# A change to a kernel

A Trainium2 kernel in raw Bass. Each change is traced through the code before it is run; then its result is given, and at the end why.

## The inputs

From the reference program:

~~~python
D_MODEL = 2048
BATCH = 1
SEQ = 256
DEPTH = 1
DEC_BATCH = 8
DEC_SEQ = 8
PAST_LEN = 2048
PAGE_SIZE = 128
MIX_WIDTH = D_MODEL
POOL_WIDTH = MIX_WIDTH // 2
POOL_WINDOWS = (2, 4, 8, 16)
POOL_GROUPS = len(POOL_WINDOWS)
POOL_GROUP_DIM = POOL_WIDTH // POOL_GROUPS
POOL_CACHE = max(POOL_WINDOWS) - 1
HG_WIDTH = MIX_WIDTH - POOL_WIDTH
HG_HEAD_DIM = 128
HG_HEADS = HG_WIDTH // HG_HEAD_DIM
CHUNK = 16
D_FF = ((8 * D_MODEL // 3 + 255) // 256) * 256
IN_COLS = POOL_WIDTH + 4 * HG_WIDTH
EPS = 1e-6
kernel_name = "hybrid_pool_hgrn2_decode_step"
_drawn_inputs = setup_inputs
def setup_inputs(seed: int = 0) -> dict:
    key = jax.random.key(seed)
    ks = jax.random.split(key, 20)
    nrm = lambda k, s, sc: jax.random.normal(k, s, jnp.float32) * sc
    return {
        "x_prompt": nrm(ks[0], (BATCH, SEQ, D_MODEL), 1.0),
        "x_sample": nrm(ks[1], (DEC_BATCH, DEC_SEQ, D_MODEL), 1.0),
        "cache_pool": nrm(ks[2], (DEPTH, DEC_BATCH, POOL_CACHE, POOL_WIDTH), 1.0),
        "state_hgrn": nrm(ks[3], (DEPTH, DEC_BATCH, HG_HEADS, HG_HEAD_DIM, HG_HEAD_DIM), 0.3),
        "lb_param": nrm(ks[4], (DEPTH + 1, HG_WIDTH), 0.1),
        "norm1": 1.0 + nrm(ks[5], (DEPTH, D_MODEL), 0.02),
        "w_in": nrm(ks[6], (DEPTH, D_MODEL, IN_COLS), D_MODEL ** -0.5),
        "w_pool": nrm(ks[7], (DEPTH, POOL_GROUPS, POOL_GROUP_DIM, POOL_GROUP_DIM), POOL_GROUP_DIM ** -0.5),
        "pool_scale": 1.0 + nrm(ks[8], (DEPTH, POOL_WIDTH), 0.02),
        "hg_norm": 1.0 + nrm(ks[9], (DEPTH, HG_WIDTH), 0.02),
        "w_o": nrm(ks[10], (DEPTH, MIX_WIDTH, D_MODEL), MIX_WIDTH ** -0.5),
        "norm2": 1.0 + nrm(ks[11], (DEPTH, D_MODEL), 0.02),
        "w_gate": nrm(ks[12], (DEPTH, D_MODEL, D_FF), D_MODEL ** -0.5),
        "w_up": nrm(ks[13], (DEPTH, D_MODEL, D_FF), D_MODEL ** -0.5),
        "w_down": nrm(ks[14], (DEPTH, D_FF, D_MODEL), D_FF ** -0.5),
        "norm_f": 1.0 + nrm(ks[15], (D_MODEL,), 0.02),
    }
def setup_inputs(seed=0):
    import zlib
    import numpy as np
    out = dict(_drawn_inputs(seed))
    spreads = {}
    factors = {'pool_scale': 5.481, 'hg_norm': 7.692, 'norm2': 4.665, 'norm_f': 2.739}
    for name, (base, spread) in spreads.items():
        noise = np.random.default_rng([zlib.crc32(name.encode()), seed]).standard_normal(out[name].shape)
        drawn = base * np.exp(spread * noise) if base else spread * noise
        out[name] = __import__('jax').numpy.asarray(drawn.astype(out[name].dtype))
    for name, factor in factors.items():
        out[name] = (out[name] * factor).astype(out[name].dtype)
    return out
~~~

## The kernel

This version passes the check below. Parts that the changes do not touch are left out, as marked.

~~~python
from contextlib import ExitStack
import concourse.bass as bass
from concourse import mybir
F32 = mybir.dt.float32
F32R = mybir.dt.float32r
BF16 = mybir.dt.bfloat16
U32 = mybir.dt.uint32
ALU = mybir.AluOpType
ACT = mybir.ActivationFunctionType
MUL, ADD, SUB = ALU.mult, ALU.add, ALU.subtract
P = 128
D = 2048
KD = D // P
HD = D // 2
TP, NB, TS = 256, 8, 8
NS = NB * TS
HB, HS = NB // 2, NS // 2
N = TP + NS
CH = 128
NC = TP // CH
PW = 1024
# ... lines 22 to 25 left out
HEADS = 8
# ... lines 27 to 31 left out
LP, LS = 7, 3
PARAMS = (("norm1", KD), ("norm2", KD), ("norm_f", KD), ("lb_param", 2 * HEADS),
          ("pool_scale", PW // P), ("hg_norm", HEADS))
C_ID = 0
# ... lines 36 to 39 left out
C_IC = C_BM + NB // 2
C_END = C_IC + NG * 16
# ... lines 42 to 51 stand in the diff
def constant_table(np):
# ... lines 53 to 70 left out
def hybrid_kernel(nc, x_prompt, x_sample, cache_pool, state_hgrn, lb_param, norm1, w_in, w_pool, pool_scale,
# ... lines 72 to 77 left out
    win_v, wo_v = by_rows(w_in[0]), by_rows(w_o[0])
    wg_v, wu_v, wd_v = by_rows(w_gate[0]), by_rows(w_up[0]), by_rows(w_down[0])
    ctx = ExitStack()
    with ctx:
        def keep(name, shape, dt=F32):
            return ctx.enter_context(nc.sbuf_tensor(name, shape, dt))
        def region(stack, tensors):
            return [stack.enter_context(nc.sbuf_tensor(n, s, d)) for n, s, d in tensors]
# ... lines 86 to 88 left out
        def sem(name):
            return ctx.enter_context(nc.semaphore(name))
# ... lines 91 to 101 left out
        ones = keep("ones_mat", [P, P])
        meanc = keep("mean_cols", [P, 2])
# ... lines 104 to 109 stand in the diff
        bp_hi = keep("mp_hi", [P, HEADS, N], F32R)
        bp_lo = keep("mp_lo", [P, HEADS, N], F32R)
# ... lines 112 to 114 left out
        bh_hi = keep("mh_hi", [P, HEADS, N], F32R)
        bh_lo = keep("mh_lo", [P, HEADS, N], F32R)
        xt, = passing([("xt", [P, 3, D], F32)])
# ... lines 118 to 120 left out
        with ExitStack() as st:
            region(st, [("pad_ffn", [P, 10 * N], F32)])
# ... lines 123 to 129 stand in the diff
        km = region(early, [(f"km{l}", [P, CH], F32) for l in range(LP)])
        ks = [kx0[:, TP:N]] + [t[:, :] for t in region(early, [(f"ks{l}", [P, NS], F32) for l in range(1, LS + 1)])]
        junk, = passing([("junk", [P, 1024], BF16)])
        UW = CACHE + TP + NB * (CACHE + TS)
        uu, wa, wb, pooled, tails = passing([
# ... lines 135 to 141 stand in the diff
        k3, v3 = region(late, [("k3", [3 * HS, 2, P], F32R), ("v3", [3 * HS, 2, P], F32R)])
# ... lines 143 to 150 stand in the diff
        zb, (SA, SB, SC, TV, TK, OT) = bank[:2], bank[2:]
        ident = cst[:, C_ID:C_ID + P]
        def pcol(name, i):
            at = 0
            for n, r in PARAMS:
                if n == name:
                    return par[:, bass.ds(i + at, 1)]
                at += r
        raw_loaded = [sem("raw_loaded0"), sem("raw_loaded1")]
        hi_ready, lo_ready, piece_used, unit_read = (sem(n) for n in ("hi_ready", "lo_ready", "piece_used", "unit_read"))
# ... lines 161 to 164 left out
        fill_done, par_t, par_ready, lb_max, lb_exp, lb_ready = (
            sem(n) for n in ("fill_done", "par_t", "par_ready", "lb_max", "lb_exp", "lb_ready"))
        dve_link, newton_step = sem("dve_link"), sem("newton_step")
        ss_ready, rms_std, rms_diag, rms_bcast, rms_ready, stat_mm = (
            sem(n) for n in ("ss_ready", "rms_std", "rms_diag", "rms_bcast", "rms_ready", "stat_mm"))
        xt_t, xres_act, ahi_ready, alo_ready = (
            sem(n) for n in ("xt_t", "xres_act", "ahi_ready", "alo_ready"))
        t_ones, tails_ready, sc_zero, acc_zero, pad_zero, cache_tr, cache_in, win_step, win_ready, fix_ready, pooled_ready = (
            sem(n) for n in ("t_ones", "tails_ready", "sc_zero", "acc_zero", "pad_zero", "cache_tr", "cache_in", "win_step", "win_ready", "fix_ready",
# ... lines 174 to 192 stand in the diff
        x2_scaled, x2_sq, x2_acc, last_sq, y_tr, y_copied, y_rec, y_scaled_a, y_scaled_v = (
            sem(n) for n in ("x2_scaled", "x2_sq", "x2_acc", "last_sq", "y_tr", "y_copied", "y_rec", "y_scaled_a",
                             "y_scaled_v"))
        block = ctx.enter_context(nc.Block())
        def after(eng, semaphore, value):
            if not isinstance(value, int) or value > 0:
                eng.wait_ge(semaphore, value)
# ... lines 200 to 204 left out
        HALF = ((0, 8), (8, 16))
# ... lines 206 to 208 left out
        def blocks_of(ap, level, n):
            return ap[:, 0:n].rearrange("p (m a j) -> p m a j", a=2, j=2 ** level)
        def times(level, n, lo, t0=0):
            m, m0 = n // 2 ** (level + 1), t0 // 2 ** (level + 1)
            return tl[level][:, m0:m0 + m, lo:lo + 2].unsqueeze(3).to_broadcast([P, m, 2, 2 ** level])
# ... lines 214 to 235 left out
        def _(sp):
            def load(n, par_, view, tiles, col):
                after(sp, lo_ready, 2 * n - 2)
                k0, nk = tiles
                sp.dma_start(raw[:, par_, 0:nk * P].rearrange("p (k c) -> p k c", c=P),
                             view[:, bass.ds(k0, nk), bass.ds(col, P)]).then_inc(raw_loaded[par_], 16)
# ... lines 242 to 252 left out
            sp.dma_start(cache_t[:, :], cache_pool[0].rearrange("b t c -> (b t) c")).then_inc(cache_loaded, 16)
            load(2, 0, win_v, (0, KD), 2 * P)
            sp.dma_start(cst[:, C_AI:C_END], consts[:, C_AI:C_END]).then_inc(masks_loaded, 16)
            sp.dma_start(wp[:, :, :, :], w_pool[0].rearrange("g (k p) d -> p g k d", p=P)).then_inc(wp_loaded, 16)
            load(3, 1, win_v, (0, KD), 3 * P)
# ... lines 258 to 274 stand in the diff
            with sp.Fori(0, BLOCKS) as b:
                with sp.Fori(0, KB) as j:
# ... lines 277 to 289 left out
        def _(pe):
            def unit(n, par_, rhs, halves=HALF, between=(None, None), tile_wait=None,
# ... lines 292 to 320 left out
            def token_stats(out_bank, parts, which, signal):
                for i, (t0, t1) in enumerate(((0, P), (P, TP), (TP, N))):
                    for src in parts:
                        last = pe.matmul(out_bank[0:t1 - t0, i:i + 1], src[:, t0:t1], meanc[:, which:which + 1],
                                         start=src is parts[0], stop=src is parts[-1])
                last.then_inc(signal, 1)
            def to_all(out_bank, signal):
                pe.matmul(out_bank[:, 0:TP].rearrange("p (c t) -> p c t", c=2)[:, 0, :], ones[:, :], dg[:, 0:P],
                          start=True, stop=True)
                pe.matmul(out_bank[:, P:TP], ones[:, :], dg[:, P:TP], start=True, stop=True)
                pe.matmul(out_bank[:, TP:N], ones[0:NS, :], dg[0:NS, TP:N], start=True, stop=True).then_inc(signal, 1)
# ... lines 332 to 404 left out
            def rec_scores(r, n):
# ... lines 406 to 416 left out
                def level(bk, at, l):
                    return pe.matmul(bk[:, at:at + P].rearrange("p (m j) -> p m j", j=2 ** l),
                                     km[l][:, :], right_half(qr[l][:, 0:TP], l), start=True, stop=True)
                for l in range(4, LP):
# ... lines 421 to 428 stand in the diff
                last.then_inc(sc_mm, 1)
                for l in range(4):
                    last = level(SB, l * P, l)
# ... lines 432 to 447 stand in the diff
                pe.wait_ge(sc_put, PUTS * r + LP - 4)
                for c in range(NC):
# ... lines 450 to 493 stand in the diff
                if k >= HEADS:
                    pe.wait_ge(gm_hi, k - HEADS + 1)
                    pe.wait_ge(gm_lo, k - HEADS + 1)
            unit(O0, 0, m_rhs, tile_wait=m_tile)
# ... lines 498 to 553 left out
        def _(act):
            def split_hi(n, par_, halves=HALF):
                act.wait_ge(raw_loaded[par_], 8 * (n - par_) + 16)
                for p, tiles in enumerate(halves):
                    hi_piece(n, par_, p, tiles)
# ... lines 559 to 625 left out
            for g in range(NG):
# ... lines 627 to 631 left out
                    state_copy(g - 1)
# ... lines 633 to 652 stand in the diff
                act.activation(kt[:, 0:2, :], TK[:, 0:TP].rearrange("p (c v) -> p c v", c=2), ACT.Copy)
# ... lines 654 to 657 left out
                for i in range(2):
                    rows = slice(i * HS, (i + 1) * HS)
                    act.activation(vt[rows, 2, :], TV[rows, TP + i * P:TP + (i + 1) * P], ACT.Copy)
                act.activation(v3[:, :, :], TV[0:3 * HS, TP:TP + 2 * P].rearrange("p (i v) -> p i v", i=2), ACT.Copy)\
# ... lines 662 to 670 stand in the diff
                act.dma_start(s0[:, :, :], state_hgrn[0, :, bass.ds(h, 1), :, :].rearrange("b o k v -> k (b o) v"))\
                   .then_inc(s0_loaded, 16)
            def rec_stores(r):
                act.wait_ge(s2_ready, r + 1)
                act.dma_start(hgrn_prompt[0, 0, bass.ds(r, 1), :, :].rearrange("o k v -> k (o v)"), s2[:, :])\
                   .then_inc(s2_stored, 16)
# ... lines 677 to 726 stand in the diff
            act.wait_ge(st_copied, NG)
            act.dma_start(pool_sample[0].rearrange("b t c -> (b t) c"), st_s[:, :]).then_inc(out_done, 16)
            act.dma_start(pool_prompt[0, 0], st_p[:, :]).then_inc(out_done, 16)
# ... lines 730 to 757 stand in the diff
                act.activation(a_hi[:, j, :], x1[:, j, :], ACT.Copy, scale=pcol("norm2", j)).then_inc(h2_hi, 1)
# ... lines 759 to 843 left out
        def _(dve):
# ... lines 845 to 849 left out
            def split_lo(n, par_, halves=HALF):
                for p, tiles in enumerate(halves):
                    lo_piece(n, par_, p, tiles)
# ... lines 853 to 859 left out
            def scaled(n, par_, out):
                done(n)
                return dve.tensor_tensor(out, zb[par_][:, 0:N], rbc[:, :], MUL)
# ... lines 863 to 868 left out
            def split_rest(out_lo, src, out_hi):
                return dve.tensor_tensor(out_lo, src, out_hi.bitcast(F32), SUB)
# ... lines 871 to 876 stand in the diff
            dve.tensor_copy(par[:, 0:KD], TK[:, 0:KD]).then_inc(par_ready, 1)
            dve.wait_ge(par_ready, 1)
            def lower_bound_max():
# ... lines 880 to 883 left out
                rows = par[:, lb0:lb0 + 2 * HEADS].rearrange("p (r h) -> p r h", r=2)
                link(dve.tensor_tensor(lbt[:, 0, :], rows[:, 0, :], rows[:, 1, :], ALU.max))
                dve.tensor_tensor(lbt[:, 1, :], rows[:, 0, :], lbt[:, 0, :], SUB)
                dve.tensor_tensor(lbt[:, 2, :], rows[:, 1, :], lbt[:, 0, :], SUB).then_inc(lb_max, 1)
            def lower_bound():
                dve.wait_ge(lb_exp, 1)
# ... lines 890 to 896 stand in the diff
                if k % 2 == 1:
# ... lines 898 to 900 left out
                src = (x1[:, k, :], bk[:, 0:N])[k % 2]
# ... lines 902 to 922 left out
            def diagonals(src, signal):
                dve.tensor_tensor(dg[:, 0:TP].rearrange("p (c t) -> p c t", c=2),
                                  ident.unsqueeze(1).to_broadcast([P, 2, P]),
                                  stat[:, src:src + 2].unsqueeze(2).to_broadcast([P, 2, P]), MUL)
                dve.tensor_scalar(dg[0:NS, TP:N], ident[0:NS, 0:NS], stat[0:NS, src + 2:src + 3], None, MUL)\
                   .then_inc(signal, 1)
# ... lines 929 to 990 left out
            def products(h):
# ... lines 992 to 994 left out
                for l in range(LP):
                    if l:
                        dve.wait_ge(prod_ready, LP * h + l)
                    m = (N if l < LS else TP) // 2 ** (l + 1)
                    dve.tensor_tensor(tl[l + 1][:, 0:m // 2, 1:3], prod_in(l, 1), prod_in(l, 2), MUL)\
                       .then_inc(prod_ready, 1)
            def queries(h):
# ... lines 1002 to 1014 stand in the diff
            def rec_scores(r):
# ... lines 1016 to 1038 left out
            def rec_sample_lo(r):
                for rows, t3, bk, ready, signal in ((slice(2 * HS, 3 * HS), v3, TV, vt_ready, v3_lo),
                                                    (slice(HS, 2 * HS), k3, TK, kt_ready, k3_lo)):
                    dve.wait_ge(ready, r + 1)
                    split_rest(t3[rows, :, :], bk[rows, TP:TP + 2 * P].rearrange("p (i v) -> p i v", i=2),
                               t3[rows, :, :]).then_inc(signal, 1)
            def rec_state(r):
# ... lines 1046 to 1051 left out
            def rec_sample_state(r):
                dve.wait_ge(sn_mm, r + 1)
                dve.wait_ge(sdec_ready, r + 1)
                for i, bk in enumerate((SA, SB)):
# ... lines 1056 to 1130 stand in the diff
            pool_means(NG - 1)
            dve.wait_ge(t_ones, 1)
# ... lines 1133 to 1162 stand in the diff
                    split_lo(O0 + 1 + j, 1 - k)
                    done(O0 + j)
                    dve.tensor_tensor(x1[:, j, :], x1[:, j, :], zb[k][:, 0:N], ADD).then_inc(unit_read, 1)
# ... lines 1166 to 1168 left out
            def ffn(b, first, final):
# ... lines 1170 to 1177 left out
                def pair(j, halves):
                    n = n0 + 2 * j
                    split_lo(n + 1, 1)
                    scaled(n, 0, zg[:, :]).then_inc(unit_read, 1)
                    split_lo(n + 2, 0, halves)
                    up(n + 1, KB * b + j, j)
# ... lines 1184 to 1191 stand in the diff
                    rms_row(2)
                    scaled(n0, 0, zg[:, :]).then_inc(unit_read, 1)
# ... lines 1194 to 1240 left out
        def _(pool):
# ... lines 1242 to 1281 left out
            def keys(h):
# ... lines 1283 to 1291 left out
                for l in range(LP):
# ... lines 1293 to 1310 left out
                    if l < LS:
# ... lines 1312 to 1357 stand in the diff
                pool.wait_ge(unit_read, O0 + j + 1)
                pool.tensor_tensor(sq[:, :], x1[:, j, :], x1[:, j, :], MUL).then_inc(x1_sq, 1)
                pool.wait_ge(x1_sq, j + 1)
                pool.tensor_tensor(acc[:, :], acc[:, :], sq[:, :], ADD).then_inc(x1_acc, 1)
# ... lines 1362 to 1391 left out
~~~

## The check

Each version is built for the chip and then run in the instruction-level simulator with its race detector on. The run must end, and the outputs must be finite and agree with the reference within bounds. A version can fail by a data race, a semaphore race, a deadlock, NaN or inf, wrong values, a read of memory that it has not written, or a refusal by the build. The simulator fills memory that was never written with NaN and refuses most reads of bytes that still belong to an earlier tile. The race detector takes semaphore waits and drains, with what follows from them, as order. Queue order serves between TensorE's matmuls and transposes, except in the row-tile case below; on another engine it does not order a compute instruction's write after an earlier compute instruction's read, whatever the distance. It also counts as data races, when nothing orders them, two engines on one PSUM bank and 32-partition quadrant, reads included; two matmuls from different row tiles of one tiling mode into one bank and quadrant; and two Pool instructions in which different Q7 cores both read or both write the same 16 partitions, the cores being counted from each operand's start partition. A wait on an engine's compute instruction covers its earlier compute instructions. Most reads of SBUF or PSUM bytes last written under another tensor's name are refused, padding included.

## Change 1, to the kernel above

~~~diff
--- before.py
+++ after.py
@@ -42,10 +42,10 @@
 U0 = 0
 H0 = PW // P
 EARLY = 5
-W2 = H0 + 6
-W7 = W2 + 4 * EARLY
-G0 = W7 + 3
+L0 = H0 + 4 * EARLY
+G0 = L0 + 3 * (HEADS - EARLY)
 O0 = G0 + HEADS - EARLY
+QSTEP = 40
 F0 = O0 + KD
 PER_BLOCK = 2 * KB + KD
 PUTS = LP + LS + 2
@@ -104,6 +104,7 @@
         rbc = keep("rms_bc", [P, N])
         stat = keep("stat", [P, 12])
         lbt = keep("lb_tmp", [P, 6, HEADS])
+        oss = keep("o_square_sums", [P, 3])
         epst = keep("eps_col", [P, 1])
         warm = keep("sqrt_warm", [P, 2])
         h_hi, h_lo = passing([("h_hi", [P, KB, N], F32R), ("h_lo", [P, KB, N], F32R)])
@@ -123,7 +124,7 @@
             yt, = region(st, [("yt", [P, 3, D], F32)])
         early = ExitStack()
         zf, = region(early, [("zf", [P, N], F32)])
-        zq, sgm, qq = region(early, [(n, [P, N], F32) for n in ("zq", "sgm", "qq")])
+        zq, = region(early, [("zq", [P, N], F32)])
         tl = region(early, [(f"t{l}", [P, (N if l <= LS else TP) // 2 ** (l + 1), 4], F32) for l in range(LP + 1)])
         qr = region(early, [(f"qr{l}", [P, N if l <= LS else TP], F32) for l in range(LP + 1)])
         kx0, kp = region(early, [("kx0", [P, N], F32), ("kp", [P, TP], F32)])
@@ -135,7 +136,9 @@
             ("uu", [P, 2, 2, UW], F32), ("wa", [P, 2, UW], F32), ("wb", [P, 2, UW], F32), ("pooled", [P, 2, N], F32),
             ("tails", [P, 2, NB * CACHE + CACHE], F32)])
         late = ExitStack()
-        vv, osb, on = region(late, [(n, [P, N], F32) for n in ("vv", "osb", "on")])
+        vv, ga = region(late, [(n, [P, N], F32) for n in ("vv", "ga")])
+        onb, = region(late, [("onb", [P, 2, N], F32)])
+        tm, qm = region(late, [("tm", [P, 3, P], F32), ("qm", [P, NB * QSTEP], F32)])
         vt, kt = region(late, [("vt", [P, 3, P], F32), ("kt", [P, 2, P], F32)])
         sc, scs = region(late, [("sc", [P, NC, CH], F32), ("scs", [NS, NS], F32)])
         s0, sn = region(late, [("s0", [P, NB, P], F32), ("sn", [P, NB, P], F32)])
@@ -143,8 +146,6 @@
         vm, = region(late, [("vm", [3 * HS, 2, HB, P], F32R)])
         s1, s2, dg = region(late, [("s1", [P, P], F32), ("s2", [P, P], F32), ("dg", [P, N], F32)])
         k_rep = dg
-        osq = dg
-        go = on
         late.close()
         early.close()
         bank = [ctx.enter_context(nc.psum_tensor(f"bank{i}", [P, 512], F32)) for i in range(8)]
@@ -174,19 +175,18 @@
                              "pooled_ready"))
         pool_mm, mp_hi_s, mp_lo_s, st_tr, st_copied, out_done = (
             sem(n) for n in ("pool_mm", "mp_hi_s", "mp_lo_s", "st_tr", "st_copied", "out_done"))
-        zf_sig, f_ready, prod_ready, zq_sig, q_ready, qr_ready, kx_ready, km_ready = (
-            sem(n) for n in ("zf_sig", "f_ready", "prod_ready", "zq_sig", "q_ready",
-                             "qr_ready", "kx_ready", "km_ready"))
+        zf_tanh, f_ready, prod_ready, q_ready, qr_ready, qm_ready, kx_ready, km_ready = (
+            sem(n) for n in ("zf_tanh", "f_ready", "prod_ready", "q_ready", "qr_ready", "qm_ready", "kx_ready",
+                             "km_ready"))
         v_tr, k_tr, vt_ready, kt_ready, vm_ready, sc_mm, sc_put, put_go = (
             sem(n) for n in ("v_tr", "k_tr", "vt_ready", "kt_ready", "vm_ready", "sc_mm", "sc_put", "put_go"))
         v_thrice, k_thrice, v3_lo, k3_lo = (sem(n) for n in ("v_thrice", "k_thrice", "v3_lo", "k3_lo"))
         st_mm, s1_ready, s2_ready, s2_stored, sdec_ready, sn_mm, sn_ready, sn_stored = (
             sem(n) for n in ("st_mm", "s1_ready", "s2_ready", "s2_stored", "sdec_ready", "sn_mm", "sn_ready", "sn_stored"))
-        o_mm, o_read, ostat_mm, ostd, orec, odiag, obc_mm, on_ready, mh_hi_s, mh_lo_s = (
-            sem(n) for n in ("o_mm", "o_read", "ostat_mm", "ostd", "orec", "odiag", "obc_mm", "on_ready", "mh_hi_s",
-                             "mh_lo_s"))
-        g_sig, g_act, osum, gated, gm_hi, gm_lo = (
-            sem(n) for n in ("g_sig", "g_act", "osum", "gated", "gm_hi", "gm_lo"))
+        o_mm, o_squared, o_std, o_rec, o_scaled, o_back, o_kept = (
+            sem(n) for n in ("o_mm", "o_squared", "o_std", "o_rec", "o_scaled", "o_back", "o_kept"))
+        g_act, gated, gm_hi, gm_lo, oss_fill, qm_zero = (
+            sem(n) for n in ("g_act", "gated", "gm_hi", "gm_lo", "oss_fill", "qm_zero"))
         x1_sq, x1_acc, h2_hi, h2_lo = (sem(n) for n in ("x1_sq", "x1_acc", "h2_hi", "h2_lo"))
         gate_act, hid_ready, hid_hi, hid_lo = (
             sem(n) for n in ("gate_act", "hid_ready", "hid_hi", "hid_lo"))
@@ -258,17 +258,16 @@
             with sp.Fori(2, (H0 // 2)) as i:
                 for k in range(2):
                     load(2 * i + k, k, win_v, (0, KD), (2 * i + k) * P)
-            for h in range(2):
+            with sp.Fori(0, EARLY) as h:
+                for j, part in enumerate((2, 1, 3, 4)):
+                    load(H0 + 4 * h + j, j % 2, win_v, (0, KD), part * PW + h * P)
+            for h in range(EARLY, HEADS):
                 for j, part in enumerate((2, 1, 3)):
-                    load(H0 + 3 * h + j, (3 * h + j) % 2, win_v, (0, KD), part * PW + h * P)
-            with sp.Fori(0, EARLY) as i:
-                load(W2 + 4 * i, 0, win_v, (0, KD), 4 * PW + i * P)
-                for j, part in enumerate((2, 1, 3)):
-                    load(W2 + 4 * i + 1 + j, 1 - j % 2, win_v, (0, KD), part * PW + (i + 2) * P)
-            for j, part in enumerate((2, 1, 3)):
-                load(W7 + j, j % 2, win_v, (0, KD), part * PW + (HEADS - 1) * P)
+                    n = L0 + 3 * (h - EARLY) + j
+                    load(n, n % 2, win_v, (0, KD), part * PW + h * P)
             for g in range(EARLY, HEADS):
-                load(G0 + g - EARLY, 1 - (g - EARLY) % 2, win_v, (0, KD), 4 * PW + g * P)
+                n = G0 + g - EARLY
+                load(n, n % 2, win_v, (0, KD), 4 * PW + g * P)
             with sp.Fori(0, KD // 2) as i:
                 for k in range(2):
                     load(O0 + 2 * i + k, k, wo_v, (0, KD), (2 * i + k) * P)
@@ -421,8 +420,8 @@
                     last = level(SC, (l - 4) * P, l)
                 last.then_inc(sc_mm, 1)
                 for c, own in enumerate((kx0[:, 0:CH], kx0[:, CH:TP])):
-                    pe.matmul(SA[:, c * CH:(c + 1) * CH], own, qq[:, c * CH:(c + 1) * CH], start=True, stop=True)
-                last = pe.matmul(SA[0:NS, TP:N], ks[0], qq[:, TP:N], start=True, stop=True)
+                    pe.matmul(SA[:, c * CH:(c + 1) * CH], own, zq[:, c * CH:(c + 1) * CH], start=True, stop=True)
+                last = pe.matmul(SA[0:NS, TP:N], ks[0], zq[:, TP:N], start=True, stop=True)
                 for l in range(LS):
                     last = pe.matmul(SA[0:NS, N + 32 * l:N + 32 * l + 32].rearrange("p (m j) -> p m j", j=2 ** l),
                                      ks[l], right_half(qr[l][:, TP:N], l), start=True, stop=True)
@@ -432,16 +431,18 @@
                 last.then_inc(sc_mm, 1)
                 pe.wait_ge(unit_read, n)
                 pe.wait_ge(v_thrice, r + 1)
-                after(pe, ostd, r)
                 pe.transpose(TV[:, 0:P], vv[:, 0:P], ident)
                 pe.transpose(TV[:, P:TP], vv[:, P:TP], ident)
                 sample_thrice(TV, v_rep).then_inc(v_tr, 1)
             def rec_s0(r):
                 pe.wait_ge(s0_loaded, 16 * (r + 1))
-                after(pe, on_ready, r)
-                for b in range(NB):
-                    t = slice(TP + b * TS, TP + (b + 1) * TS)
-                    pe.matmul(OT[:, t], s0[:, b, :], qr[LS][:, t], start=(b == 0), stop=False)
+                pe.wait_ge(qm_ready, r + 1)
+                out = OT[:, TP:TP + P]
+                for i in range(HB):
+                    for j in range(2):
+                        b = HB * j + i
+                        at = QSTEP * b - TS * i
+                        pe.matmul(out[j * HS:(j + 1) * HS, :], qm[:, at:at + HS], s0[:, b, :], start=(i == 0), stop=False)
             def rec_state(r):
                 pe.wait_ge(vt_ready, r + 1)
                 pe.wait_ge(kt_ready, r + 1)
@@ -450,44 +451,57 @@
                     last = pe.matmul(SC[:, c * P:(c + 1) * P], kt[:, c, :], vt[:, c, :], start=True, stop=True)
                 last.then_inc(st_mm, 1)
             def rec_out(r):
+                if isinstance(r, int) and r > EARLY:
+                    pe.wait_ge(o_kept, r - EARLY)
+                else:
+                    after(pe, gated, r)
                 rec_s0(r)
                 pe.wait_ge(s1_ready, r + 1)
                 pe.wait_ge(sc_put, PUTS * (r + 1))
-                pe.matmul(OT[:, 0:CH], vt[:, 0, :], sc[:, 0, :], start=False, stop=False)
-                pe.matmul(OT[:, CH:TP], vt[:, 1, :], sc[:, 1, :], start=False, stop=False)
-                pe.matmul(OT[:, CH:TP], s1[:, :], qr[LP][:, CH:TP], start=False, stop=False)
-                pe.matmul(OT[:, TP:N], vt[0:NS, 2, :], scs[:, :], start=False, stop=True).then_inc(o_mm, 1)
+                pe.matmul(OT[0:NS, TP:TP + P], scs[:, :], vt[0:NS, 2, :], start=False, stop=True)
+                pe.matmul(OT[:, 0:P], sc[:, 0, :], vt[:, 0, :], start=True, stop=True)
+                pe.matmul(OT[:, P:TP], sc[:, 1, :], vt[:, 1, :], start=True, stop=False)
+                pe.matmul(OT[:, P:TP], qr[LP][:, CH:TP], s1[:, :], start=False, stop=True).then_inc(o_mm, 1)
                 pe.wait_ge(vm_ready, r + 1)
                 pe.wait_ge(k3_lo, r + 1)
                 for i, bk in enumerate((SA, SB)):
                     last = pe.matmul(bk[:, :].rearrange("p (b v) -> p b v", v=P), k3[:, i, :], vm[:, i, :, :],
                                      start=True, stop=True)
                 last.then_inc(sn_mm, 1)
-            def rec_stat(r):
-                pe.wait_ge(o_read, 2 * (r + 1))
-                token_stats(TV, (osq,), 1, ostat_mm)
-            def rec_bcast(r):
-                pe.wait_ge(odiag, r + 1)
-                to_all(OT, obc_mm)
-            def window(n, par_, r, count):
+            def rec_back(r):
+                pe.wait_ge(o_scaled, r + 1)
+                pe.transpose(OT[:, 0:P], tm[:, 0, :], ident)
+                pe.transpose(OT[:, P:TP], tm[:, 1, :], ident)
+                pe.transpose(OT[:, TP:N], tm[0:NS, 2, :], ident[0:NS, 0:NS]).then_inc(o_back, 1)
+            def scored(n, par_, r):
                 unit(n, par_, a_rhs, between=(lambda: rec_scores(r, n), lambda: rec_state(r)))
-                unit(n + 1, 1 - par_, a_rhs, between=(lambda: rec_out(r), lambda: rec_stat(r)))
-                unit(n + 2, par_, a_rhs, between=(None, lambda: rec_bcast(r)))
-                if count == 4:
-                    unit(n + 3, 1 - par_, a_rhs)
+            def put_out(n, par_, r):
+                unit(n, par_, a_rhs, between=(lambda: rec_out(r), None))
+            def turned_back(n, par_, r):
+                unit(n, par_, a_rhs, between=(None, lambda: rec_back(r)))
             unit(H0, 0, a_rhs, between=(lambda: pool_states(NG - 1), None))
             unit(H0 + 1, 1, a_rhs)
             unit(H0 + 2, 0, a_rhs, between=(lambda: pool_product(NG - 1), None))
-            window(H0 + 3, 1, 0, 3)
-            with pe.Fori(0, EARLY) as i:
-                window(W2 + 4 * i, 0, i + 1, 4)
-            window(W7, 0, HEADS - 2, 3)
-            def last_bcast(k):
-                if k == HEADS:
-                    rec_bcast(HEADS - 1)
-            unit(G0, 1, a_rhs, between=(lambda: rec_scores(HEADS - 1, G0), lambda: rec_state(HEADS - 1)))
-            unit(G0 + 1, 0, a_rhs, between=(lambda: rec_out(HEADS - 1), lambda: rec_stat(HEADS - 1)))
-            unit(G0 + 2, 1, a_rhs, after_tile=last_bcast)
+            scored(H0 + 3, 1, 0)
+            with pe.Fori(0, EARLY - 1) as i:
+                put_out(H0 + 4 * i + 4, 0, i)
+                turned_back(H0 + 4 * i + 5, 1, i)
+                unit(H0 + 4 * i + 6, 0, a_rhs)
+                scored(H0 + 4 * i + 7, 1, i + 1)
+            put_out(L0, 0, EARLY - 1)
+            turned_back(L0 + 1, 1, EARLY - 1)
+            unit(L0 + 2, 0, a_rhs)
+            for r in range(EARLY, HEADS - 1):
+                n = L0 + 3 * (r - EARLY) + 3
+                scored(n, n % 2, r)
+                put_out(n + 1, (n + 1) % 2, r)
+                turned_back(n + 2, n % 2, r)
+            scored(G0, 1, HEADS - 1)
+            put_out(G0 + 1, 0, HEADS - 1)
+            def last_back(k):
+                if k == 12:
+                    rec_back(HEADS - 1)
+            unit(G0 + 2, 1, a_rhs, after_tile=last_back)
             def m_tile(k):
                 if k == 0:
                     pe.wait_ge(mp_lo_s, HEADS)
@@ -633,20 +647,21 @@
                 split_hi(U0 + 2 * g + 2, 0)
                 if g >= 1:
                     pool_hi(g - 1)
-            def forget(h, n, gates=0):
+            def forget(h, n):
                 act.wait_ge(unit_read, n + 1)
-                after(act, q_ready, h)
-                after(act, g_act, gates)
-                act.activation(sgm[:, :], zf[:, :], ACT.Sigmoid).then_inc(zf_sig, 1)
+                act.activation(zf[:, :], zf[:, :], ACT.Tanh, scale=0.5).then_inc(zf_tanh, 1)
                 after(act, kx_ready, (LP + 1) * h)
                 after(act, qr_ready, (LP + 1) * h)
-                act.wait_ge(zf_sig, h + 1)
-                act.activation(tl[0][:, :, 1:3], sgm[:, :].rearrange("p (m a) -> p m a", a=2), ACT.Identity,
-                               bias=lbt[:, 4, bass.ds(h, 1)], scale=lbt[:, 5, bass.ds(h, 1)]).then_inc(f_ready, 1)
-            def sigmoid_q(h, n):
+                act.wait_ge(zf_tanh, h + 1)
+                act.activation(tl[0][:, :, 1:3], zf[:, :].rearrange("p (m a) -> p m a", a=2), ACT.Identity,
+                               bias=lbt[:, 3, bass.ds(h, 1)], scale=lbt[:, 5, bass.ds(h, 1)]).then_inc(f_ready, 1)
+            def silu_q(h, n):
                 act.wait_ge(unit_read, n + 1)
-                act.wait_ge(f_ready, h + 1)
-                act.activation(sgm[:, :], zq[:, :], ACT.Sigmoid).then_inc(zq_sig, 1)
+                act.activation(zq[:, :], zq[:, :], ACT.Silu).then_inc(q_ready, 1)
+            def silu_g(g, n):
+                act.wait_ge(unit_read, n + 1)
+                after(act, gm_lo, g)
+                act.activation(ga[:, :], zf[:, :], ACT.Silu).then_inc(g_act, 1)
             def rec_tokens(r):
                 act.wait_ge(k_tr, r + 1)
                 after(act, sn_mm, r)
@@ -662,9 +677,23 @@
                    .then_inc(vt_ready, 1)
             def rec_squares(r):
                 act.wait_ge(o_mm, r + 1)
-                after(act, on_ready, r)
-                act.activation(osq[:, :], OT[:, 0:N], ACT.Square).then_inc(o_read, 1)
-                act.activation(osb[:, :], OT[:, 0:N], ACT.Copy).then_inc(o_read, 1)
+                after(act, o_back, r)
+                for i in range(3):
+                    rows = P if i < 2 else NS
+                    last = act.activation(tm[0:rows, i, :], OT[0:rows, i * P:(i + 1) * P], ACT.Square,
+                                          accum_out=oss[0:rows, i:i + 1])
+                last.then_inc(o_squared, 1)
+                act.wait_ge(o_squared, r + 1)
+                after(act, o_rec, r)
+                act.activation(stat[:, 6:9], oss[:, :], ACT.Identity, bias=epst[:, 0:1], scale=1.0 / P)
+                act.activation(stat[:, 0:3], oss[:, :], ACT.Sqrt, bias=epst[:, 0:1], scale=1.0 / P).then_inc(o_std, 1)
+            def rec_scale(r):
+                act.wait_ge(newton_step, 4 * (r + 2))
+                for i in range(3):
+                    rows = P if i < 2 else NS
+                    last = act.activation(tm[0:rows, i, :], OT[0:rows, i * P:(i + 1) * P], ACT.Copy,
+                                          scale=stat[0:rows, 3 + i:4 + i])
+                last.then_inc(o_scaled, 1)
             def load_s0(h):
                 act.wait_ge(o_mm, h)
                 act.wait_ge(sdec_ready, h)
@@ -677,50 +706,34 @@
                 act.wait_ge(sn_ready, r + 1)
                 act.dma_start(hgrn_sample[0, :, bass.ds(r, 1), :, :].rearrange("b o k v -> k (b o) v"), sn[:, :, :])\
                    .then_inc(sn_stored, 16)
-            def rec_std(r):
-                act.wait_ge(ostat_mm, r + 1)
-                after(act, odiag, r)
-                act.activation(stat[:, 6:8], TV[:, 0:2], ACT.Identity, bias=epst[:, 0:1])
-                act.activation(stat[0:NS, 8:9], TV[0:NS, 2:3], ACT.Identity, bias=epst[0:NS, 0:1])
-                act.activation(stat[:, 0:2], TV[:, 0:2], ACT.Sqrt, bias=epst[:, 0:1])
-                act.activation(stat[0:NS, 2:3], TV[0:NS, 2:3], ACT.Sqrt, bias=epst[0:NS, 0:1]).then_inc(ostd, 1)
-            def rec_hi(r):
-                act.wait_ge(on_ready, r + 1)
-                act.activation(bh_hi[:, r, :], on[:, :], ACT.Copy).then_inc(mh_hi_s, 1)
-            def gate_sigmoid(h, n, head):
-                act.wait_ge(unit_read, n + 1)
-                act.wait_ge(q_ready, head + 1)
-                act.activation(sgm[:, :], zf[:, :], ACT.Sigmoid).then_inc(g_sig, 1)
             def gate_split(h):
                 act.wait_ge(gated, h + 1)
-                act.activation(bh_hi[:, h, :], go[:, :], ACT.Copy).then_inc(gm_hi, 1)
-            def window(n, par_, h, r):
-                split_hi(n + 1, 1 - par_)
-                rec_tokens(r)
-                forget(h, n)
-                split_hi(n + 2, par_)
+                act.activation(bh_hi[:, h, :], ga[:, :], ACT.Copy).then_inc(gm_hi, 1)
+            def turn(n, h, r):
+                split_hi(n + 1, 1)
+                silu_g(r, n - 1)
                 rec_squares(r)
                 load_s0(h)
                 rec_stores(r)
-                sigmoid_q(h, n + 1)
-                split_hi(n + 3, 1 - par_)
-                rec_std(r)
-                rec_hi(r)
-            def gate_window(n, g, h, r):
-                split_hi(n + 1, 1)
+                forget(h, n)
+                split_hi(n + 2, 0)
+                rec_scale(r)
+                silu_q(h, n + 1)
+                split_hi(n + 3, 1)
+                gate_split(r)
+                split_hi(n + 4, 0)
+            def short_turn(n, h, r):
+                a = n % 2
+                split_hi(n + 1, 1 - a)
                 rec_tokens(r)
-                gate_sigmoid(g, n, r)
-                split_hi(n + 2, 0)
-                gate_split(g)
+                forget(h, n)
+                split_hi(n + 2, a)
                 rec_squares(r)
                 load_s0(h)
                 rec_stores(r)
-                forget(h, n + 1, g + 1)
-                split_hi(n + 3, 1)
-                rec_std(r)
-                sigmoid_q(h, n + 2)
-                split_hi(n + 4, 0)
-                rec_hi(r)
+                silu_q(h, n + 1)
+                split_hi(n + 3, 1 - a)
+                rec_scale(r)
             split_hi(H0 + 1, 1)
             tail_copy(NG - 1)
             state_copy(NG - 1)
@@ -730,28 +743,43 @@
             act.wait_ge(t_ones, 1)
             forget(0, H0)
             split_hi(H0 + 2, 0)
-            sigmoid_q(0, H0 + 1)
+            silu_q(0, H0 + 1)
             split_hi(H0 + 3, 1)
             pool_hi(NG - 1)
             act.wait_ge(sc_zero, 1)
             act.dma_start(s0[:, :, :], state_hgrn[0, :, 0, :, :].rearrange("b k v -> k b v")).then_inc(s0_loaded, 16)
-            window(H0 + 3, 1, 1, 0)
-            with act.Fori(0, EARLY) as i:
-                gate_window(W2 + 4 * i, i, i + 2, i + 1)
-            window(W7, 0, HEADS - 1, HEADS - 2)
+            split_hi(H0 + 4, 0)
+            rec_tokens(0)
+            with act.Fori(0, EARLY - 1) as i:
+                turn(H0 + 4 * i + 4, i + 1, i)
+                rec_tokens(i + 1)
             act.wait_ge(out_done, 32)
+            n = L0
+            split_hi(n + 1, 1)
+            silu_g(EARLY - 1, n - 1)
+            rec_squares(EARLY - 1)
+            load_s0(EARLY)
+            rec_stores(EARLY - 1)
+            forget(EARLY, n)
+            split_hi(n + 2, 0)
+            rec_scale(EARLY - 1)
+            silu_q(EARLY, n + 1)
+            split_hi(n + 3, 1)
+            gate_split(EARLY - 1)
+            short_turn(L0 + 3, EARLY + 1, EARLY)
+            short_turn(L0 + 6, EARLY + 2, EARLY + 1)
             split_hi(G0 + 1, 0)
             rec_tokens(HEADS - 1)
-            gate_sigmoid(EARLY, G0, HEADS - 1)
+            silu_g(EARLY, G0)
             split_hi(G0 + 2, 1)
             gate_split(EARLY)
             rec_squares(HEADS - 1)
             rec_stores(HEADS - 1)
-            gate_sigmoid(EARLY + 1, G0 + 1, HEADS - 1)
+            silu_g(EARLY + 1, G0 + 1)
             split_hi(O0, 0)
             gate_split(EARLY + 1)
-            rec_std(HEADS - 1)
-            gate_sigmoid(EARLY + 2, G0 + 2, HEADS - 1)
+            rec_scale(HEADS - 1)
+            silu_g(EARLY + 2, G0 + 2)
             gate_split(EARLY + 2)
             def h2_part(j):
                 act.wait_ge(unit_read, O0 + j + 1)
@@ -871,6 +899,7 @@
             dve.memset(ones[:, :], 1.0).then_inc(fill_done, 1)
             dve.memset(meanc[:, 0:1], 1.0 / D)
             dve.memset(meanc[:, 1:2], 1.0 / P)
+            dve.memset(oss[:, :], 1.0)
             dve.memset(epst[:, :], EPS).then_inc(fill_done, 1)
             dve.memset(stat[:, :], 0.5).then_inc(fill_done, 1)
             dve.wait_ge(par_t, 1)
@@ -890,7 +919,8 @@
                 link(dve.tensor_tensor(lbt[:, 3, :], lbt[:, 1, :], lbt[:, 2, :], ADD))
                 link(dve.reciprocal(lbt[:, 0, :], lbt[:, 3, :]))
                 link(dve.tensor_tensor(lbt[:, 4, :], lbt[:, 1, :], lbt[:, 0, :], MUL))
-                dve.tensor_scalar(lbt[:, 5, :], lbt[:, 4, :], -1.0, 1.0, MUL, ADD).then_inc(lb_ready, 1)
+                dve.tensor_scalar(lbt[:, 5, :], lbt[:, 4, :], -0.5, 0.5, MUL, ADD)
+                dve.tensor_scalar(lbt[:, 3, :], lbt[:, 4, :], 0.5, 0.5, MUL, ADD).then_inc(lb_ready, 1)
             for k in range(KD):
                 bk = (SA, SB, SC, TV)[k % 4]
                 dve.wait_ge(ahi_ready, k + 1)
@@ -1002,13 +1032,17 @@
                 dve.wait_ge(q_ready, h + 1)
                 after(dve, o_mm, h)
                 dve.tensor_tensor(qr[0][:, :].rearrange("p (m a) -> p m a", a=2),
-                                  qq[:, :].rearrange("p (m a) -> p m a", a=2), tl[0][:, :, 1:3], MUL)\
+                                  zq[:, :].rearrange("p (m a) -> p m a", a=2), tl[0][:, :, 1:3], MUL)\
                    .then_inc(qr_ready, 1)
                 for l in range(LP):
-                    n = N if l < LS else TP
+                    n = N if l < LS - 1 else TP
                     dve.wait_ge(qr_ready, (LP + 1) * h + l + 1)
+                    if l == LS - 1:
+                        dve.tensor_tensor(qm[:, :].rearrange("p (b t) -> p b t", t=QSTEP)[:, :, 0:TS]
+                                          .rearrange("p b (a j) -> p b a j", a=2),
+                                          blocks_of(qr[l][:, TP:N], l, NS), times(l, NS, 0, TP), MUL).then_inc(qm_ready, 1)
                     dve.tensor_tensor(blocks_of(qr[l + 1], l, n), blocks_of(qr[l], l, n), times(l, n, 0), MUL)\
-                       .then_inc(qr_ready, 1)
+                        .then_inc(qr_ready, 1)
             def mask(col, n, l, rows=P):
                 m = cst[0:rows, col:col + n].bitcast(U32)
                 return m.rearrange("p (m j) -> p m j", j=2 ** l)
@@ -1056,75 +1090,51 @@
                     part = sn[:, 4 * i:4 * i + 4, :]
                     last = dve.tensor_tensor(part, part, bk[:, :].rearrange("p (b v) -> p b v", v=P), ADD)
                 last.then_inc(sn_ready, 1)
-            def rec_rms(r):
-                dve.wait_ge(ostd, r + 1)
-                after(dve, obc_mm, r)
-                dve.reciprocal(stat[:, 3:6], stat[:, 0:3]).then_inc(orec, 1)
-                dve.wait_ge(orec, r + 1)
+            def rec_newton(r):
+                dve.wait_ge(o_std, r + 1)
+                after(dve, o_scaled, r)
+                dve.reciprocal(stat[:, 3:6], stat[:, 0:3]).then_inc(o_rec, 1)
+                dve.wait_ge(o_rec, r + 1)
                 newtons[0] = 4 * (r + 1)
                 newton(stat[:, 3:6], stat[:, 6:9], stat[:, 9:12])
-                diagonals(3, odiag)
-            def rec_norm(r):
-                dve.wait_ge(obc_mm, r + 1)
-                after(dve, mh_hi_s, r)
-                dve.scalar_tensor_tensor(out=on[:, :], in0=osb[:, :], scalar=pcol("hg_norm", r), in1=OT[:, 0:N],
-                                         op0=MUL, op1=MUL).then_inc(on_ready, 1)
-            def rec_lo(r):
-                dve.wait_ge(mh_hi_s, r + 1)
-                split_rest(bh_lo[:, r, :], on[:, :], bh_hi[:, r, :]).then_inc(mh_lo_s, 1)
-            def gate_read(n, par_):
-                scaled(n, par_, zf[:, :]).then_inc(unit_read, 1)
-            def gate_apply(h):
-                after(dve, gm_lo, h)
-                dve.tensor_tensor(go[:, :], bh_hi[:, h, :].bitcast(F32), bh_lo[:, h, :].bitcast(F32), ADD)\
-                   .then_inc(osum, 1)
-                dve.wait_ge(osum, h + 1)
-                gate_product(h)
-            def gate_product(h):
-                dve.wait_ge(g_act, h + 1)
-                dve.tensor_tensor(go[:, :], go[:, :], zq[:, :], MUL).then_inc(gated, 1)
-                dve.wait_ge(gm_hi, h + 1)
-                split_rest(bh_lo[:, h, :], go[:, :], bh_hi[:, h, :]).then_inc(gm_lo, 1)
+            def rec_gate(r, src):
+                dve.wait_ge(g_act, r + 1)
+                dve.scalar_tensor_tensor(out=ga[:, :], in0=src, scalar=pcol("hg_norm", r), in1=ga[:, :],
+                                         op0=MUL, op1=MUL).then_inc(gated, 1)
+            def gate_lo(r):
+                dve.wait_ge(gm_hi, r + 1)
+                split_rest(bh_lo[:, r, :], ga[:, :], bh_hi[:, r, :]).then_inc(gm_lo, 1)
             def values(n, par_):
                 done(n)
                 out, src = thrice(v_rep, zb[par_][:, TP:N])
                 dve.tensor_tensor(out, src, thrice(v_rep, rbc[:, TP:N])[1], MUL).then_inc(v_thrice, 1)
                 turned(n, par_).then_inc(unit_read, 1)
-            def window(n, par_, h, r):
+            def first_part(n, par_, r):
+                split_lo(n + 1, 1 - par_)
+                rec_sample_state(r)
+                dve.wait_ge(g_act, r + 1)
+                scaled(n, par_, zf[:, :]).then_inc(unit_read, 1)
+            def second_part(n, par_, h, r):
+                split_lo(n + 1, 1 - par_)
+                products(h)
+                rec_newton(r)
+                scaled(n, par_, zq[:, :]).then_inc(unit_read, 1)
+            def third_part(n, par_, h, r):
+                split_lo(n + 1, 1 - par_)
+                dve.wait_ge(o_back, r + 1)
+                rec_gate(r, OT[:, 0:N])
+                queries(h)
+                gate_lo(r)
+                values(n, par_)
+            def scores_part(n, par_, r):
                 split_lo(n + 1, 1 - par_)
                 rec_scores(r)
                 rec_sample_lo(r)
                 scaled(n, par_, zf[:, :]).then_inc(unit_read, 1)
                 rec_state(r)
-                split_lo(n + 2, par_)
-                rec_sample_state(r)
-                products(h)
-                scaled(n + 1, 1 - par_, zq[:, :]).then_inc(unit_read, 1)
-                split_lo(n + 3, 1 - par_)
-                rec_rms(r)
-                queries(h)
-                values(n + 2, par_)
-                rec_norm(r)
-                rec_lo(r)
-            def gate_window(n, g, h, r):
-                split_lo(n + 1, 1)
-                rec_scores(r)
-                rec_sample_lo(r)
-                gate_read(n, 0)
-                rec_state(r)
-                split_lo(n + 2, 0)
-                gate_apply(g)
-                rec_sample_state(r)
-                scaled(n + 1, 1, zf[:, :]).then_inc(unit_read, 1)
-                split_lo(n + 3, 1)
-                products(h)
-                rec_rms(r)
-                scaled(n + 2, 0, zq[:, :]).then_inc(unit_read, 1)
-                split_lo(n + 4, 0)
-                queries(h)
-                rec_norm(r)
-                rec_lo(r)
-                values(n + 3, 1)
+            def keep_out(r):
+                dve.wait_ge(o_back, r + 1)
+                dve.tensor_copy(onb[:, r - EARLY, :], OT[:, 0:N]).then_inc(o_kept, 1)
             split_lo(H0 + 1, 1)
             scaled(H0, 0, zf[:, :]).then_inc(unit_read, 1)
             split_lo(H0 + 2, 0)
@@ -1133,30 +1143,48 @@
             products(0)
             scaled(H0 + 1, 1, zq[:, :]).then_inc(unit_read, 1)
             split_lo(H0 + 3, 1)
-            queries(0)
             pool_lo(NG - 1)
             dve.wait_ge(sc_zero, 1)
+            queries(0)
             values(H0 + 2, 0)
-            window(H0 + 3, 1, 1, 0)
-            with dve.Fori(0, EARLY) as i:
-                gate_window(W2 + 4 * i, i, i + 2, i + 1)
-            window(W7, 0, HEADS - 1, HEADS - 2)
-            split_lo(G0 + 1, 0)
-            rec_scores(HEADS - 1)
-            rec_sample_lo(HEADS - 1)
-            gate_read(G0, 1)
-            rec_state(HEADS - 1)
+            scores_part(H0 + 3, 1, 0)
+            with dve.Fori(0, EARLY - 1) as i:
+                first_part(H0 + 4 * i + 4, 0, i)
+                second_part(H0 + 4 * i + 5, 1, i + 1, i)
+                third_part(H0 + 4 * i + 6, 0, i + 1, i)
+                scores_part(H0 + 4 * i + 7, 1, i + 1)
+            first_part(L0, 0, EARLY - 1)
+            second_part(L0 + 1, 1, EARLY, EARLY - 1)
+            third_part(L0 + 2, 0, EARLY, EARLY - 1)
+            for r in range(EARLY, HEADS - 1):
+                n = L0 + 3 * (r - EARLY) + 3
+                a = n % 2
+                if r > EARLY:
+                    keep_out(r - 1)
+                scores_part(n, a, r)
+                split_lo(n + 2, a)
+                rec_sample_state(r)
+                products(r + 1)
+                scaled(n + 1, 1 - a, zq[:, :]).then_inc(unit_read, 1)
+                split_lo(n + 3, 1 - a)
+                rec_newton(r)
+                queries(r + 1)
+                values(n + 2, a)
+            keep_out(HEADS - 2)
+            scores_part(G0, 1, HEADS - 1)
             split_lo(G0 + 2, 1)
-            gate_apply(EARLY)
+            rec_gate(EARLY, onb[:, 0, :])
             rec_sample_state(HEADS - 1)
-            gate_read(G0 + 1, 0)
+            gate_lo(EARLY)
+            scaled(G0 + 1, 0, zf[:, :]).then_inc(unit_read, 1)
             split_lo(O0, 0)
-            gate_apply(EARLY + 1)
-            rec_rms(HEADS - 1)
-            gate_read(G0 + 2, 1)
-            rec_norm(HEADS - 1)
-            dve.wait_ge(on_ready, HEADS)
-            gate_product(HEADS - 1)
+            rec_gate(EARLY + 1, onb[:, 1, :])
+            rec_newton(HEADS - 1)
+            gate_lo(EARLY + 1)
+            scaled(G0 + 2, 1, zf[:, :]).then_inc(unit_read, 1)
+            dve.wait_ge(o_back, HEADS)
+            rec_gate(EARLY + 2, OT[:, 0:N])
+            gate_lo(EARLY + 2)
             with dve.Fori(0, KD // 2) as i:
                 for k in range(2):
                     j = 2 * i + k
@@ -1184,8 +1212,8 @@
                 if first:
                     split_lo(n0 + 1, 1)
                     dve.wait_ge(rms_std, 2)
-                    dve.reciprocal(stat[:, 3:6], stat[:, 0:3]).then_inc(orec, 1)
-                    dve.wait_ge(orec, HEADS + 1)
+                    dve.reciprocal(stat[:, 3:6], stat[:, 0:3]).then_inc(o_rec, 1)
+                    dve.wait_ge(o_rec, HEADS + 1)
                     newtons[0] = 4 * (HEADS + 1)
                     newton(stat[:, 3:6], stat[:, 6:9], stat[:, 9:12])
                     diagonals(3, rms_diag)
@@ -1312,46 +1340,32 @@
                         last = pool.tensor_tensor(blocks_of(ks[l + 1], l, NS), blocks_of(ks[l], l, NS),
                                                   times(l, NS, 2, TP), MUL)
                     last.then_inc(kx_ready, 1)
-            def query(h):
-                pool.wait_ge(zq_sig, h + 1)
-                pool.tensor_tensor(qq[:, :], zq[:, :], sgm[:, :], MUL).then_inc(q_ready, 1)
             def key_copies(h):
                 pool.wait_ge(kx_ready, (LP + 1) * (h + 1))
-                after(pool, obc_mm, h)
+                after(pool, k_tr, h)
                 out, src = thrice(k_rep, ks[LS])
                 one = ones[:, 0:2].unsqueeze(2).unsqueeze(3).to_broadcast([P, 2, 3, HS])
                 pool.tensor_tensor(out, src, one, MUL).then_inc(k_thrice, 1)
-            def gate(h):
-                pool.wait_ge(g_sig, h + 1)
-                pool.tensor_tensor(zq[:, :], zf[:, :], sgm[:, :], MUL).then_inc(g_act, 1)
-            def window(h, r):
-                rec_sample(r)
-                keys(h)
-                query(h)
-                key_copies(h)
             pool.wait_ge(fill_done, 3)
             pool.wait_ge(masks_loaded, 16)
             keys(0)
-            query(0)
             key_copies(0)
             pool.wait_ge(pooled_ready, NG)
             pool.wait_ge(st_tr, NG)
             pool.wait_ge(pool_mm, 2 * NG)
             pool.memset(sc[:, :, :], 0.0)
+            pool.memset(qm[:, :], 0.0)
             pool.memset(scs[:, :], 0.0).then_inc(sc_zero, 1)
-            window(1, 0)
-            with pool.Fori(0, EARLY) as i:
-                rec_sample(i + 1)
-                gate(i)
-                keys(i + 2)
-                query(i + 2)
-                key_copies(i + 2)
-            window(HEADS - 1, HEADS - 2)
-            rec_sample(HEADS - 1)
+            rec_sample(0)
+            with pool.Fori(1, EARLY) as h:
+                keys(h)
+                key_copies(h)
+                rec_sample(h)
             for h in range(EARLY, HEADS):
-                gate(h)
+                keys(h)
+                key_copies(h)
+                rec_sample(h)
             pool.wait_ge(gm_lo, HEADS)
-            pool.wait_ge(mh_lo_s, HEADS - 1)
             pool.memset(acc[:, :], 0.0).then_inc(acc_zero, 1)
             pool.wait_ge(acc_zero, 1)
             with pool.Fori(0, KD) as j:
~~~

### Trace

1. The diff in order:
   - Unit numbering: L0 = 28, G0 = 37, O0 = 40, and QSTEP = 40.
   - `oss` is new. `sgm` and `qq` leave `early`. `osb` and `on` leave `late`; `ga`, `onb`, `tm` and `qm` enter. The aliases `osq` and `go` go.
   - Semaphores are renamed or removed; `o_squared`, `o_scaled`, `o_back`, `o_kept` and `qm_ready` are new.
   - SP loads are reordered.
   - PE: output bank OT holds tokens on partitions, and `rec_back` transposes.
   - ACT: Tanh and the Silu of `silu_q` in place, the Silu of `silu_g` from `zf` into `ga`, row sums into `oss`, `rec_scale`.
   - DVE: `lbt` columns 3 and 5, `qm` in queries, `rec_newton`, `rec_gate`, `keep_out`.
   - Pool: memset of `qm`, loops without gates.

2. Unit numbers. Each load uses `n % 2` or `j % 2` from an even base (8, 28), and `split_hi` waits `8 * (n - par_) + 16`. For n = 28, raw_loaded[0] needs 240, which is 15 even loads 0..28. For n = 37, raw_loaded[1] needs 304, which is 19 odd loads 1..37. The counts agree, and PE, ACT and DVE use the same parities.

3. `qm` windows. `at = QSTEP * b - TS * i` with b = 4j+i gives 160j+32i. For j=0, i=3 the window is 96..128 and block 3 lies at 120..128, window columns 24..31. For j=1, i=0 the window is 160..192 with block 4 at 160. Each window holds one block and zeros. Pool's memset precedes `sc_zero`, and the DVE's `queries(0)` now follows that wait. A rewrite follows `after(dve, o_mm, h)`, and `o_mm` covers the earlier PE reads.

4. OT accumulation bits. Could the later `start=True` matmuls destroy the sample rows? The i=0 matmuls clear quadrants 0 and 1 separately, and the scs product adds on both. Only then does `OT[:, 0:P]` start. The Trainium skill's PSUM page says a first matmul clears bits, not data, over the bank and the written quadrants, so the finished sample sums stay. `OT[:, P:TP]` starts last and its second term finds its bits set. The result holds.

5. OT reuse. `rec_out(r)` waits `gated` r up to r=5, then `o_kept` 1 and 2 for r=6, 7. `rec_gate(r-1)` or `keep_out` is the last reader, so both overwrites are ordered. `rec_back(r)` overwrites OT after `o_scaled`, which follows the squares on ACT.

6. Statistics. ACT writes `oss` rows 0:64 of column 2; rows 64:128 hold 1.0 from the memset, so the full read is finite. `rec_scale` waits newton_step 4(r+2): 8 for head 0 and 36 for head 7, matching `newtons[0] = 4 * (r + 1)` plus four steps. The next write of `oss`, `stat` and `tm` on ACT follows that wait and `o_back`.

7. Gates. `zf` is overwritten by the gate after `rec_newton` of the earlier head and after f_ready. The next `scaled` into `zf` follows `g_act`, through `rec_gate`. `silu_g(g)` waits `gm_lo` g before rewriting `ga`. In the loop, gate_lo waits `gm_hi`, which ACT gives after `split_hi(n+3)`, and that needs only earlier units. No cycle appears.

8. Forget algebra: sigmoid(z) = 0.5 + 0.5 tanh(z/2). lb + (1-lb)·sigmoid = (0.5+0.5 lb) + (0.5-0.5 lb)·tanh, as columns 3 and 5 give. `lbt` 3 is rewritten after the linked reciprocal read it. This is right.

9. Memory layout. `late` and the passing group start where `early` ends, and `early` has shrunk by two [P, N] tiles, 2560 bytes. Does anything depend on that distance? New `early`:
   - zf and zq: 2560.
   - tl: 2560+1280+640+320+128+64+32+16 = 5040.
   - qr: 4·1280 + 4·1024 = 9216.
   - kx0 and kp: 2304.
   - km: 7·512 = 3584.
   - ks: 3·256 = 768.
   - The total is 23472 bytes; before it was 26032.

10. What else sits there? `xt, = passing([("xt", [P, 3, D], F32)])` takes 3·2048·4 = 24576 bytes. The passing helper is left out. Its use (`junk` and then `uu` before `late`) reads as a region that is released at once, so the next tensors reuse its bytes. Lines 118 to 120 are left out. `region(st, [("pad_ffn", [P, 10 * N], F32)])` pads over something placed at this base, and `acc` is zeroed only after `gm_lo` reaches HEADS, which fits scratch that reuses this base, not permanent tensors. On that reading `early` starts where `xt` starts.

11. Then `junk, = passing([("junk", [P, 1024], BF16)])` covers bytes 23472 to 25520, while `xt` reaches 24576. The overlap is 1104 bytes, the last 276 floats of `xt[:, 2, :]`. Formerly `junk` began at 26032, clear of `xt` by 1456 bytes. Small allocation padding, a few tens of bytes, does not restore a 1104-byte gap.

12. Are `junk` and `xt` live together? The lines that use them are left out. A bf16 scratch of 1024 columns, half of D, fits the discarded output of the squares of the input rows in `xt`, while PE transposes `xt` (`xt_t`). Writing `junk` for rows 0 and 1 would then hit the tail of tile 2 while its DMA writes it or PE reads it, and no wait in the old layout needed to separate them. If waits happen to order them, the later read of `xt` finds bytes of another tensor instead.

13. Remaining: the late tensors over `uu` (`vv`, `ga`, `onb`, `tm`) and, but for `sc`, over `wa` (the rest of `qm`, `vt`, `kt`) are all first written after `sc_zero`, which follows `pooled_ready`, `st_tr` and `pool_mm`. `dg` lies past 18200 bytes of that base, so `key_copies(0)` does not touch the pool buffers.

14. Weighing: the head pipeline traces clean, and its riskiest access, `qm`, closes on `sc_zero` and `o_mm`. The layout shift brings `junk` onto the end of `xt` at the very start. It depends on hidden placement lines, though the printed sizes point one way. The forecast is a data race there; a refused read of bytes under another name is the second possibility.

Verdict before the run: it fails with a data race (chance of passing: 36 in 100).

### Result

The version failed with a data race.

~~~text
RaceCondition: Single-core race (core 0)
WRITE(junk) without proper synchronization with prior op WRITE(xt) that updates x_loaded12 to 16, but this WRITE only waited on x_loaded12 >= 0. The prior op is SDMA packets on HWDGE queue of SP (qSPDynamicHW) engines 0,1,2,3,4,5,6,7,8,9,10,11,12,13,14,15 (#6 on engine 0).
Prior Instruction I-58 :  SP DMACopy out=[dt.float32@xt_set+5120:[[6144, 64], [1, 1024]]] in=[dt.float32@in_x_sample_set+1024:[[2048, 64], [1, 1024]]] queue=qSPDynamicHW mode=Copy oob_is_err=True cce_op=AluOpType.bypass single_packet=False ant_dge_precooked=False  update:S[x_loaded12]+=16
Current Instruction I-3927 : ACT Activation wait:S[x_loaded00]>=16 out=[dt.bfloat16@junk_set:[[1024, 128], [1, 1024]], dt.float32@stat_set:[[12, 128], [1, 1]]] in=[dt.float32@xt_set:[[6144, 128], [1, 1024]], 0, 1, 0] func=ActivationFunctionType.Square  update:S[ss_ready]++1
~~~

## Trying a fix

Steps 9 to 12 found it. The ACT Square I-3927 writes `junk`; its only printed wait is x_loaded00, not the x_loaded12 of I-58, the SP load into `xt`. Beside `junk`, the `uu` group also moved down 2560 bytes, so both need their old distance.

~~~diff
--- before.py
+++ after.py
@@ -131,7 +131,7 @@
         km = region(early, [(f"km{l}", [P, CH], F32) for l in range(LP)])
         ks = [kx0[:, TP:N]] + [t[:, :] for t in region(early, [(f"ks{l}", [P, NS], F32) for l in range(1, LS + 1)])]
-        junk, = passing([("junk", [P, 1024], BF16)])
+        _, junk = passing([("pad_junk", [P, 2 * N], F32), ("junk", [P, 1024], BF16)])
         UW = CACHE + TP + NB * (CACHE + TS)
-        uu, wa, wb, pooled, tails = passing([
+        _, uu, wa, wb, pooled, tails = passing([("pad_pool", [P, 2 * N], F32),
             ("uu", [P, 2, 2, UW], F32), ("wa", [P, 2, UW], F32), ("wb", [P, 2, UW], F32), ("pooled", [P, 2, N], F32),
             ("tails", [P, 2, NB * CACHE + CACHE], F32)])
~~~

Each pad is 2560 bytes, exactly what `early` lost, so `junk` and `uu` return to the distances that passed. The pool group now ends 20760 bytes past the end of `early`, before `dg` at 27136, so the peak should not grow. `vv`, `onb` and `qm` overlie the pool buffers differently, but their first writes follow `sc_zero`. The remaining risk is a later fault in the new head pipeline that this race hid, or the left-out `passing` helper. Chance of passing: 68 in 100.

The patched version passed the check.

The run confirms that the race goes away with `junk` at its old distance, and by the byte counts neither `junk` nor `uu` covers the tail of `xt` any longer. The patched version was not run on a chip. "both need their old distance" says too much: 1104 bytes already clear `xt`, and no run shows whether `uu` needs its pad. `qm` does not follow `sc_zero`: Pool's memset writes it before that signal. `vv` (bytes 0 to 1280 past the end of `early`) lies on the pad, not on the pool buffers. One pad in `early` would also move the late tensors up by 2560 bytes, past the about 208 KiB that a kernel can use. No wait is added; nothing of the change is lost.

## Why change 1 failed

The deciding rule is that accesses through two tensors to the same bytes must be ordered where one of them writes, and for a DMA only the full completion count says the data has landed. The race message shows the first half, and the Trainium skill's DMA page gives the second. Before the change the larger `early` kept the two tensors apart, so no wait was needed. A chip is harmed too: if the DMA lands first, the discarded squares overwrite the tail of the sample rows.

The trace in hindsight. Steps 9 to 12 decided it, and their byte counts hold. Two details elsewhere are false, and neither changes the outcome. Step 7 says that the next `scaled` into `zf` follows `g_act` through `rec_gate`; for heads 0 to 4 it is `first_part` that waits with `dve.wait_ge(g_act, r + 1)`, and `rec_gate` comes later. Step 13 says that the late tensors are all first written after `sc_zero`; the first write of `qm` is Pool's memset before that signal, and Pool's own waits on `pooled_ready`, `st_tr` and `pool_mm` order it.

Steps 10 to 12 rested on left-out lines: the passing helper, the common base, and the use of `junk`. The message settles the use and the missing wait, and supports the base.

The patched version keeps the order of matmuls that step 4 traced, and it passed, so the check bears that step's result out. The refused read named in step 14 was not reached; the patched version removes the overlap it needed.

To carry over. When tiles are removed from a region that shares its base with an earlier scratch tensor, add up in bytes where the next tensor now starts, and check that its accesses are ordered against those of the earlier tensor on the bytes that it newly covers.
